# A change to a kernel

A Trainium2 kernel in raw Bass. Each change is traced through the code before it is run; then its result is given, and at the end why.

## The inputs

From the reference program:

~~~python
D_MODEL = 1024
BATCH = 1
SEQ = 1024
DEPTH = 2
NORM_EPS = 1e-6
D_FF = 4 * D_MODEL
QBLK = 128
NEG_INF = -1e30
FORCE_SCORE = 1e4
NUM_BUCKETS = 32
MAX_DISTANCE = 1024
LRU_WIDTH = D_MODEL // 2
LRU_BLOCKS = 8
LRU_BLOCK_DIM = LRU_WIDTH // LRU_BLOCKS
CONV_WIDTH = 4
LRU_C = 8.0
MLA_HEADS = 8
MLA_NOPE = 64
MLA_ROPE = 32
MLA_QK = MLA_NOPE + MLA_ROPE
MLA_V = 64
MLA_Q_RANK = 384
MLA_KV_RANK = 256
ROPE_THETA = 10000.0
HY_SPLITS = (LRU_WIDTH, LRU_WIDTH, MLA_Q_RANK, MLA_KV_RANK, MLA_ROPE)
HY_IN = sum(HY_SPLITS)
HY_OUT = LRU_WIDTH + MLA_HEADS * MLA_V
NSA_HEADS = 16
NSA_GROUPS = 2
NSA_HPG = NSA_HEADS // NSA_GROUPS
NSA_DK = 64
NSA_DV = 64
NSA_KV = NSA_GROUPS * NSA_DK
CMP_BLOCK = 32
CMP_STRIDE = 16
CMP_HIDDEN = 256
SLC_BLOCK = 64
SLC_TOPN = 8
WINDOW = 512
NSA_SPLITS = (NSA_HEADS * NSA_DK,) + (NSA_KV,) * 6 + (3 * NSA_HEADS,)
NSA_IN = sum(NSA_SPLITS)
NSA_OUT = NSA_HEADS * NSA_DV
N_EVEN = (DEPTH + 1) // 2
N_ODD = DEPTH // 2
~~~

The reference program's inputs, by name, type and shape:

~~~text
x: float32 [1, 1024, 1024]
rel_bias: float32 [32, 16]
norm_mix: float32 [2, 1024]
norm_mlp: float32 [2, 1024]
mlp_w1: float32 [2, 1024, 4096]
mlp_w2: float32 [2, 4096, 1024]
hy_w_in: float32 [1, 1024, 1696]
lru_conv_w: float32 [1, 4, 512]
lru_conv_b: float32 [1, 512]
lru_wa: float32 [1, 8, 64, 64]
lru_ba: float32 [1, 8, 64]
lru_wx: float32 [1, 8, 64, 64]
lru_bx: float32 [1, 8, 64]
lru_lambda: float32 [1, 512]
mla_q_norm: float32 [1, 384]
mla_kv_norm: float32 [1, 256]
mla_w_uq: float32 [1, 384, 768]
mla_w_ukv: float32 [1, 256, 1024]
mla_qn_q: float32 [1, 96]
mla_qn_k: float32 [1, 96]
hy_w_out: float32 [1, 1024, 1024]
nsa_w_in: float32 [1, 1024, 1840]
nsa_cmp_pos_k: float32 [1, 32, 64]
nsa_cmp_w1_k: float32 [1, 2048, 256]
nsa_cmp_w2_k: float32 [1, 256, 64]
nsa_cmp_pos_v: float32 [1, 32, 64]
nsa_cmp_w1_v: float32 [1, 2048, 256]
nsa_cmp_w2_v: float32 [1, 256, 64]
nsa_q_norm: float32 [1, 64]
nsa_k_norm: float32 [1, 3, 64]
nsa_w_out: float32 [1, 1024, 1024]
~~~

## The kernel

This version passes the check below. Parts that the changes do not touch are left out, as marked.

~~~python
from contextlib import ExitStack
import concourse.bass as bass
from concourse import mybir
F32 = mybir.dt.float32
F32R = mybir.dt.float32r
ALU = mybir.AluOpType
ACT = mybir.ActivationFunctionType
AX = mybir.AxisListType.X
P = 128
S = 1024
D = 1024
NT = S // P
KC = D // P
HALF = 512
# ... lines 15 to 26 left out
NCMP = 63
# ... lines 28 to 33 left out
RW = (WB + 1) * P
# ... lines 35 to 49 left out
M_PIECE = (P_MLP0, P_MLP1 - 4 + MLP_PIECES)
N_UP = 14
N_DOWN = 14
N_W = N_UP + N_DOWN
SUB_ORDER = (11, 12, 0, 1, 2, 3, 4, 5, 6, 7, 8, 9, 10, 13)
# ... lines 55 to 64 left out
def build_program(nc, xT, pieces, cst, sel, prm, gatew, relx, onehot, w1c, w2c, blkind, out):
    ctx = ExitStack()
    with ctx:
        base = (nc.sbuf_base + 63) // 64 * 64
        A0, A_W = 0, 14848
        B0 = A0 + A_W
        W0 = B0 + 16384
        G0 = W0 + 16384
        C0 = G0 + 4096
        def at(name, word, shape, dt=F32):
            return nc.alloc_sbuf_tensor_at(name, shape, dt, offset=base + 4 * word)
# ... lines 76 to 79 left out
        ps = ctx.enter_context(nc.psum_tensor("ps", [P, 8, HALF], F32))
# ... lines 81 to 102 left out
        xr1 = small("xr1", 8)
        xeps = small("xeps", 8)
        sm = small("sm", 32)
        gains = small("gains", 4)
        csm = small("csm", 16)
        cse = small("cse", 16)
        assert (top[0]) * 4 + base <= nc.sbuf_usable_end, (top[0] * 4 + base, nc.sbuf_usable_end)
# ... lines 110 to 115 stand in the diff
        xsq = at("xsq", G0, [P, 2, S])
        xacc = at("xacc", G0 + 2048, [P, S])
        xrs = at("xrs", A0 + 10240, [P, S])
        xdiag = at("xdiag", A0 + 8192, [P, NT, P])
        NA, ND, NU, NQ = ([at("%s%d" % (n, k), o, [P] + shape) for k, o in enumerate((o1, o2))]
                          for n, o1, o2, shape in (("nah", G0, A0 + 13312, [HALF]), ("ndh", G0 + 512, A0 + 13824, [4, P]),
                                                   ("nuh", G0 + 1024, A0 + 8192, [2, HALF]),
                                                   ("nqh", G0 + 2048, A0 + 12288, [2, HALF])))
        U_hi = at("U_hi", B0, [P, KC, S], F32R)
        U_lo = at("U_lo", B0 + 8192, [P, KC, S], F32R)
        W_hi = at("W_hi", W0, [P, 4, PIECE], F32R)
        W_lo = at("W_lo", W0 + 8192, [P, 4, PIECE], F32R)
        W_hi0 = at("W_hi0", B0 + 14336, [P, PIECE], F32R)
        U_lo2 = at("U_lo2", A0 + 8192, [P, 2, S], F32R)
        W_raw = at("W_raw", W0 + 8192, [P, 4, PIECE])
        RING = [A0 + 8192 + 1024 * i for i in range(4)] + [G0 + 1024 * i for i in range(3)]
        RH = [at("RH%d" % i, o, [P, HALF], F32R) for i, o in enumerate(RING)]
        RL = [at("RL%d" % i, o + HALF, [P, HALF], F32R) for i, o in enumerate(RING)]
        RT = [at("RT%d" % i, o + HALF, [P, HALF]) for i, o in enumerate(RING)]
        RAW = [at("RAW%d" % k, o, [P, 4, HALF]) for k, o in enumerate((A0 + 12288, W0 + 6144))]
        RAW8 = [at("RAW8_%d" % k, o, [P, KC, COLS]) for k, o in enumerate((A0 + 12288, W0 + 6144))]
        SH = [at("SH%d" % k, W0 + 2048 * k, [P, 4, HALF], F32R) for k in range(3)]
        SL = [at("SL%d" % k, W0 + 8192 + 2048 * k, [P, 4, HALF], F32R) for k in range(3)]
        HOA = [at("HOA%d" % k, A0 + 2048 * k, [P, 4, HALF]) for k in range(2)]
# ... lines 140 to 146 stand in the diff
        RHA = at("RHA", W0 + 4096, [P, 4, HALF])
        RHB = at("RHB", W0 + 12288, [P, 3, HALF])
        RHC = at("RHC", W0 + 13824, [P, HALF])
        U_raw = at("U_raw", B0 + 8192, [P, KC, S])
        U_rawh = at("U_rawh", B0, [P, KC, S])
        oh = at("oh", A0 + 11264, [33, ES_N + EW_N + 1120])
# ... lines 153 to 160 left out
        LX, LA, LI = ([at("%s%d" % (n, k), o + 1024 * j, [P, S]) for k, o in enumerate((G0, A0 + 4096))]
                      for j, n in enumerate(("xc", "lra", "lri")))
# ... lines 163 to 167 left out
        K = at("K", B0, [P, NT, MH, MQK])
        V = at("V", B0 + 6144, [P, NT, MH * MV])
        kvl_hi = at("kvl_hi", G0, [P, KVC, S], F32R)
        kvl_lo = at("kvl_lo", G0 + 2048, [P, KVC, S], F32R)
        ql_hi = at("ql_hi", B0 + 10240, [P, QRC, S], F32R)
        ql_lo = at("ql_lo", B0 + 13312, [P, QRC, S], F32R)
# ... lines 174 to 176 left out
        QK = [at("QK0", W0 + 4096, [P, 4, S]), at("QK1", B0 + 10240, [P, 4, S])]
        MX = [at("MX%d" % k, o, [P, S]) for k, o in enumerate([G0 + 1024 * k for k in range(4)] + [W0 + 1024 * k for k in range(3)])]
        MT = [at("MT%d" % k, o, [P, S]) for k, o in enumerate((W0 + 3072, W0 + 9216, W0 + 10240, W0 + 11264))]
        CM = at("CM", W0 + 8192, [P, S])
# ... lines 181 to 187 left out
        W1C = [at("W1C%d" % k, o, [P, 8, CMP_HID]) for k, o in enumerate((W0 + 4096, W0 + 12288, B0, W0 + 14336))]
        TP = [at("TP%d" % k, o, [P, NG, 16, NCMP]) for k, o in enumerate((A0 + 12288, B0 + 6144))]
        HCT = at("HCT", B0 + 8192, [P, 4, 2, NCMP])
# ... lines 191 to 193 left out
        CKN = at("CKN", W0 + 12288, [NCMP, NG, DK])
        CKD = at("CKD", W0 + 12416, [NCMP, NG, 2, DK])
        CKH = at("CKH", W0 + 12672, [P, NG, 2, DK], F32R)
        CV = at("CV", W0 + 12928, [DK + NCMP, NG, DK])
        CKL = at("CKL", W0 + 13056, [P, NG, 2, DK], F32R)
        KSS = at("KSS", B0, [P, NG, S], F32R)
        KS2 = at("KS2", B0 + 2048, [P, NG, S], F32R)
        KWS = at("KWS", B0 + 4096, [P, NG, S], F32R)
        KW2 = at("KW2", W0 + 8192, [P, NG, S], F32R)
        QHH = at("QHH", B0 + 6144, [P, 2, S], F32R)
        QLM = at("QLM", B0 + 8192, [P, 2, S], F32R)
        RSB = at("RSB", B0 + 10240, [P, 2, S])
        QHH2 = at("QHH2", W0 + 4096, [P, 2, S], F32R)
        QLM2 = at("QLM2", W0 + 6144, [P, 2, S], F32R)
        RSB2 = at("RSB2", W0 + 10240, [P, 2, S])
        RWB = at("RWB", B0 + 12288, [P, 4, RW])
        PT = [at("PT%d" % k, o, [P, S]) for k, o in enumerate((G0 + 3072, A0 + 12288, A0 + 13312, B0 + 14848))]
        PX = [at("PX%d" % k, o, [P, S]) for k, o in enumerate([W0 + 1024 * k for k in range(4)] + [G0 + 1024 * k for k in range(3)])]
        PW = [at("PW%d" % k, o, [P, RW]) for k, o in enumerate([W0 + RW * k for k in range(6)] + [G0 + RW * k for k in range(4)])]
# ... lines 213 to 216 left out
        SCO = at("SCO", W0 + 15864, [P, NT, NSEL])
        REP = at("REP", W0 + 15992, [P, NT, NSEL])
        M8 = at("M8", W0 + 16120, [P, NT, 8])
        CB = at("CB", W0 + 10240, [P, NG, HPG, CB_N])
        STQ = at("STQ", B0 + 10240, [P, 2, NT, 2, DK])
        PC = [at("PC%d" % k, W0 + 13312 + 512 * k, [P, 4, 2, DK]) for k in range(4)]
        PACC = [at("PACC%d" % k, o, [P, NT, NCMP]) for k, o in enumerate((B0 + 15872, W0 + 15360))]
# ... lines 224 to 228 left out
        hm_d = dram("hm_d", [P, KC, S])
        hid_d = dram("hid_d", [N_UP, P, 7, HALF])
# ... lines 231 to 270 left out
            def at(self, n):
                return self.sem, self.base + n
# ... lines 273 to 277 left out
        u_lod = Again(l_exp, 4)
        u_lop = Again(l_ix, 4)
        f_up = Again(l_aa, 4)
        f_copy = Again(l_t2, 4)
        f_hid = Again(l_mult, 4)
        f_relu = Again(l_b, 8)
        sq21 = Again(l_scan, 4)
        f_dn = Again(l_done, 4)
        f_ev = Again(m_g, 5)
        f_res = Again(m_hi, 5)
        q_hi = Again(m_lo, 5)
        q_lo = Again(m_rs, 1)
# ... lines 290 to 292 left out
        r_back = Again(sp_act, 1)
# ... lines 294 to 307 left out
        e_add, e_max, e_sub, e_exp, e_norm, e_mul, e_clamp, e_acc, e_gated, e_tpev, e_o = (
            sem("c_" + x) for x in "add max sub exp norm mul clamp acc gated tpev o".split())
        i_tpev, i_dve, i_mtrev, i_sv = (sem("imp_" + x) for x in "tpev dve mtrev saved".split())
        a_in = [sem("head_q_in0"), sem("head_q_in1")]
        r_in = [sem("head_bias_in0"), sem("head_bias_in1")]
        w_bias = [sem("window_bias_in0"), sem("window_bias_in1")]
        x_qk, x_max, x_exp, x_ri, x_nm, turned, x_cpa, x_cpv, x_pv, w_ev, x_ev = (
# ... lines 315 to 321 stand in the diff
        def sub_tile(b, i):
            if b == 2:
                c, t = ((0, T1), (1, T1), (2, T1), (3, T1), (6, T0), (7, T0), (4, T1))[i]
                return U_hi[:, c, t], U_lo[:, c, t]
            if i in (0, 1, 6):
                c = (2 * i if i < 2 else 4) + b
                return U_hi[:, c, T0], U_lo[:, c, T0]
            k, c = (i - 2) // 2, (i - 2) % 2 * 2 + b
            return SH[k][:, c, :], SL[k][:, c, :]
        def sub_raw(q, i):
            if q < 2:
                return HO[1 - q][i]
# ... lines 334 to 337 left out
            return (U_rawh, U_raw)[(i - 1) // 3][:, 5 + (i - 1) % 3, T1]
        def sub_no(L, q, i):
            return 95 * L + 7 * q + i + 1 - 3 * (q > 1)
        def sub_late(L, i):
            return q_lop, 3 * L + i - 3
        def sub_free(L, q, i):
            if q < 2:
                return f_up.at(7 * (14 * L + 13) + (1, 1, 2, 2, 3, 3, 4)[i])
            if q == 2:
                return f_up.at(7 * (14 * L + 14))
            return f_dn.at(14 * (14 * L + 2 * ((q - 3) // 2) + 1) + 2 * i + 2)
        def ring_free(L, n, i):
            if n == 0:
                return p_out.at(128 * L + 64 * (i // 6 + 1))
            if n <= N_UP:
                return f_up.at(7 * (14 * L + n - 1) + i + 1)
            return f_dn.at(14 * (14 * L + n - 15) + 2 * i + 2)
        def unit_ready(L, n, i):
            w = N_W * L + n
            return u_lod.at(5 * w + i + 1) if i < 5 else u_lop.at(2 * w + i - 4)
        def stored(L, u):
            return f_out[u % 2].at(32 * (6 * L + (5 if u == 13 else u // 2) + 1))
        def quarter(n, q):
            if n < N_UP:
                return RAW8[n % 2][:, q // 2 * 4:q // 2 * 4 + 4, q % 2 * P:(q % 2 + 1) * P]
            return RAW[n % 2][:, q, :].rearrange("p (k c) -> p k c", k=2)
        def ring(t, n):
            return t[:].rearrange("p (k c) -> p k c", k=4 if n < N_UP else 2)
        def units_in(L, n):
            return 16 * (14 * L + n // 2 + 1) + 16 * sum(m >= N_UP and m % 2 == n % 2 for m in range(n + 1)) + 16 * 7 * L
        def dram_piece(p):
            return p if p < P_IN1 else p - 4 + MLP_PIECES
        U_BANKS = ((4, 5, 6), (0, 1, 2))
# ... lines 371 to 406 left out
        M_NO = {x: n for n, x in enumerate(M_SEQ)}
# ... lines 408 to 486 left out
        NO = {x: n for n, x in enumerate(SEQ)}
# ... lines 488 to 504 left out
        def mlp_pe(pe, first_units, mm3, piece_read, pieces_read_now, sum_squares, spread, p0, layer):
            n0 = MLP_UNITS * layer
            k = 2 * layer + 1
# ... lines 508 to 522 left out
            def down(n, s):
                pe.wait_ge(hl, (n + n0) * 4 + 6)
                for dc in range(KC):
                    pe.wait_ge(dn_free, (n + n0) * 8 + dc + 1)
                    for k in range(4):
                        if s == 0 and dc == 0 and k % 2 == 0:
                            pe.wait_ge(ready, p0 + 3 + k // 2)
                        c = 4 * (k // 2) + 2 * (k % 2) + dc // 4
                        w = slice(HALF + dc % 4 * P, HALF + (dc % 4 + 1) * P)
                        last = mm3(ps[:, 4 + dc % 4, :], U_hi[:, c, w], U_lo[:, c, w], hid_hi[s][:, k, :], hid_lo[s][:, k, :],
                                   k == 0, k == 3)
                    last.then_inc(dn_ready, 1)
                    if s == 1 and dc == 7:
                        pieces_read_now(2, dn_ready, (n + n0) * 8 + 9)
                    if n == MLP_UNITS - 1 and layer == 0 and dc == 0:
                        sum_squares(2, 0)
                    if n == MLP_UNITS - 1 and layer == 0 and dc == 2:
                        spread(2, 0)
            def fast_up(u):
                gu = N_UP * layer + u
                for i in range(7):
                    b = U_BANKS[u % 2][PROD_BANK[i]]
                    pe.wait_ge(*unit_ready(layer, u, i))
                    if u == 0 and i in (1, 2, 4, 5):
                        pe.wait_ge(*s_slo.at(4 * layer + (1, 2, 0, 3, 4)[i - 1]))
                    if u == 1 and i == 0:
                        pe.wait_ge(up_free, 8 * layer + 12)
                    if i == 0 and u >= 2:
                        pe.wait_ge(*f_relu.at(gu - 1))
                    elif i == 1 and u >= 2:
                        pe.wait_ge(*f_hid.at(10 * (gu - 2) + 5))
                    elif i == 2:
                        pe.wait_ge(*f_copy.at(3 * gu + 1))
                    elif i == 3 and u >= 2:
                        pe.wait_ge(*f_hid.at(10 * (gu - 2) + 1))
# ... lines 558 to 564 stand in the diff
                                   k == 0 and i in (0, 1, 3), k == 3, i not in (0, 1, 3))
                    last.then_inc(f_up.sem, 1)
            def fast_down(d):
                gd, n = N_DOWN * layer + d, N_UP + d
                for i in range(7):
                    pe.wait_ge(*unit_ready(layer, n, i))
                    if d % 2 == 0:
                        pe.wait_ge(*q_lo.at(sub_no(layer, d + 1, min(i, 6 if d else 3))))
# ... lines 573 to 579 stand in the diff
                        pe.wait_ge(*f_ev.at(11 * (gd - 1)))
                    elif i == 1 and d:
                        pe.wait_ge(*f_ev.at(11 * (gd - 1) + 10))
                    elif i == 3 and d:
                        pe.wait_ge(*f_ev.at(11 * (gd - 1) + 7))
                    for m in range(2):
                        if i in (2, 4, 5, 6):
                            pe.wait_ge(*f_ev.at(11 * gd + EV[(0, 2, 1, 4)[(2, 4, 5, 6).index(i)]][m]))
# ... lines 588 to 592 left out
                        last.then_inc(f_dn.sem, 1)
# ... lines 594 to 603 left out
            for u in range(N_UP):
                fast_up(u)
            for d in range(N_DOWN):
                fast_down(d)
            pe.wait_ge(*f_ev.at(11 * N_DOWN * (layer + 1)))
            down(0, 0)
            down(1, 1)
        def mlp_act(act, layer):
            A = nc.scalar.activation
            L = layer
            def plain_relu(s, m):
                act.wait_ge(up_ready, (s + MLP_UNITS * L) * 4 + m + 1)
                A(PH[s][m][:], ps[:, m, :], ACT.Relu).then_inc(up_free, 1)
            def plain_square(s, m):
                act.wait_ge(up_free, (s + MLP_UNITS * L) * 4 + m + 5)
# ... lines 619 to 622 left out
            def comb_high(j):
# ... lines 624 to 626 left out
                if j == 3:
                    act.wait_ge(up_ready, (1 + MLP_UNITS * L) * 4 + 4)
                src = (H[:, 4:8, T1], H[:, 0:4, T0], H[:, 0:4, T1], H[:, 4:8, T0])[j]
                A(SH[j][:] if j < 3 else U_hi[:, 0:4, T1], src, ACT.Copy).then_inc(s_shi.sem, 1)
            def unit_high(n, i):
                w = N_W * L + n
# ... lines 633 to 637 left out
                src = ring(RT[i], n) if i in (1, 2) else quarter(n, (B11, None, None, B21, B12, B22, B11)[i])
                A(ring(RH[i], n), src, ACT.Copy).then_inc(u_hi.sem, 1)
            def put_aside(u, j):
                gu = N_UP * L + u
                act.wait_ge(*f_up.at(7 * gu + j + 1))
                if u:
                    act.wait_ge(*f_hid.at(10 * (gu - 1) + (1, 3, 5)[j]))
                A((CX, CW, CY)[j][:], ps[:, U_BANKS[u % 2][(0, 2, 0)[j]], :], ACT.Copy).then_inc(f_copy.sem, 1)
            def hidden_last(u):
                gu = N_UP * L + u
                act.wait_ge(*f_up.at(7 * gu + 7))
                if u:
                    act.wait_ge(*f_hid.at(10 * (gu - 1) + 8))
                A(H21[:], ps[:, U_BANKS[u % 2][0], :], ACT.Relu).then_inc(f_relu.sem, 1)
                act.wait_ge(*f_relu.at(gu + 1))
                A(H21[:], H21[:], ACT.Square).then_inc(sq21.sem, 1)
            def sub_high(q, i):
                if q == 0:
                    act.wait_ge(*f_hid.at(10 * (14 * L + 11) + 10))
                elif q == 1:
                    act.wait_ge(*f_hid.at(10 * (14 * L + 12) + 10))
# ... lines 659 to 680 left out
            for u in range(N_UP):
                for i in range(7):
                    if i < 3:
                        put_aside(u, i)
                    if i == 6:
                        if u == N_UP - 1:
                            sub_high(1, 6)
                        hidden_last(u)
                    if u == N_UP - 1 and i < 3:
# ... lines 690 to 692 left out
                    if u == N_UP - 1 and i >= 3:
# ... lines 694 to 697 left out
            for d in range(N_DOWN - 1):
                for i in range(7):
                    unit_high(N_UP + d + 1, i)
                    if d + 2 < N_DOWN:
                        sub_high(d + 2, i)
            for j in range(2):
                act.wait_ge(*p_in.at(64 * (L + 1)))
                A(U_hi[:, 4 * j:4 * j + 4, T1], U_raw[:, 4 * j:4 * j + 4, T1], ACT.Copy).then_inc(split_hi, 1)
            for s in range(2):
                act.wait_ge(*f_dn.at(14 * (14 * L + 13) + (8, 14)[s]))
                for m in range(4):
                    A(hid_hi[s][:, m, :], PHR[s][:, m, :], ACT.Copy).then_inc(hh, 1)
        def mlp_dve(dve, sum_first, norm_steps, layer):
            V_ = nc.vector
            n0 = MLP_UNITS * layer
            L = layer
            def comb_sum(j):
                A11, A12, A21, A22 = H[:, 0:4, T0], H[:, 4:8, T0], H[:, 0:4, T1], H[:, 4:8, T1]
# ... lines 716 to 721 left out
            def comb_low(j):
                dve.wait_ge(*s_shi.at(4 * L + j + 1))
                src = (H[:, 4:8, T1], H[:, 0:4, T0], H[:, 0:4, T1], H[:, 4:8, T0])[j]
                hi, lo = (SH[j][:], SL[j][:]) if j < 3 else (U_hi[:, 0:4, T1], U_lo[:, 0:4, T1])
                V_.tensor_tensor(lo, src, hi.bitcast(F32), ALU.subtract).then_inc(s_slo.sem, 1)
            def unit_low(n, i):
                w = N_W * L + n
                dve.wait_ge(*u_hi.at(7 * w + i + 1))
                if i == 2:
                    dve.wait_ge(*u_add.at(4 * w + 4))
                src = ring(RT[i], n) if i in (1, 2) else quarter(n, (B11, None, None, B21, B12)[i])
                V_.tensor_tensor(ring(RL[i], n), src, ring(RH[i], n).bitcast(F32),
                                 ALU.subtract).then_inc(u_lod.sem, 1)
            def hidden_out(u, j):
                gu = N_UP * L + u
# ... lines 737 to 749 stand in the diff
                dve.wait_ge(*sq21.at(gu + 1))
                dve.wait_ge(*f_hid.at(10 * gu + 6))
                V_.tensor_tensor(t[1], H21[:], t[6], ALU.add).then_inc(f_hid.sem, 1)
                V_.tensor_tensor(t[4], t[0], H21[:], ALU.subtract).then_inc(f_hid.sem, 1)
                dve.wait_ge(*f_hid.at(10 * gu + 7))
                V_.tensor_tensor(t[2], t[1], t[0], ALU.subtract).then_inc(f_hid.sem, 1)
                dve.wait_ge(*f_hid.at(10 * gu + 9))
                V_.tensor_tensor(t[5], t[3], t[2], ALU.subtract).then_inc(f_hid.sem, 1)
            def sub_low(q, i):
                dve.wait_ge(*q_hi.at(98 * L + 7 * q + i + 1))
                hi, lo = sub_tile(q % 3, i)
                V_.tensor_tensor(lo, sub_raw(q, i), hi.bitcast(F32), ALU.subtract).then_inc(q_lo.sem, 1)
            def collect(d, i):
                gd = N_DOWN * L + d
                c0, c1 = (4 if i in (1, 2, 4, 5) else 0) + 2 * (d % 2), T1 if i in (1, 4, 6) else T0
                b = down_bank(d, i)
                first = d == 0 and i in (0, 1, 2, 6)
                if i in (0, 1, 2, 4):
                    for m in range(2):
                        o = H[:, c0 + m, c1]
                        dve.wait_ge(*f_dn.at(14 * gd + 2 * i + m + 1))
                        if i == 4:
                            dve.wait_ge(*f_ev.at(11 * gd + EV[1][m]))
                        elif d >= 2:
                            dve.wait_ge(*f_ev.at(11 * (gd - 2) + EV[(3, 4, 5)[i]][m]))
                        if first:
                            V_.tensor_copy(o, ps[:, b[m], :]).then_inc(f_ev.sem, 1)
                        else:
                            V_.tensor_tensor(o, o, ps[:, b[m], :], ALU.add).then_inc(f_ev.sem, 1)
                    return
                o = H[:, c0:c0 + 2, c1]
                dve.wait_ge(*f_dn.at(14 * gd + 2 * i + 2))
                if i < 6:
                    dve.wait_ge(*f_ev.at(11 * gd + (2 if i == 3 else 6)))
                elif d >= 2:
                    dve.wait_ge(*f_ev.at(11 * (gd - 2) + 11))
                if first:
                    V_.tensor_copy(o, ps[:, b[0]:b[0] + 2, :]).then_inc(f_ev.sem, 1)
                else:
                    V_.tensor_tensor(o, o, ps[:, b[0]:b[0] + 2, :], ALU.add).then_inc(f_ev.sem, 1)
# ... lines 790 to 797 stand in the diff
                                 ).then_inc(hl, 1)
            comb_sum(0)
            comb_sum(1)
            comb_sum(2)
            comb_low(0)
            comb_sum(3)
            comb_low(1)
            for i in range(3):
                unit_low(0, i)
            comb_low(2)
            unit_low(0, 3)
            unit_low(0, 4)
            comb_low(3)
            for u in range(N_UP - 1):
                unit_low(u + 1, 0)
                if u:
                    hidden_sums(u - 1)
                for i in range(1, 3):
                    unit_low(u + 1, i)
                for i in range(3):
                    hidden_out(u, i)
# ... lines 819 to 836 stand in the diff
            dve.wait_ge(*q_lo.at(sub_no(L, 1, 3)))
            collect(0, 0)
            hidden_sums(N_UP - 1)
            dve.wait_ge(q_lop, 3 * (L + 1))
            for d in range(N_DOWN):
                for i in range(7):
                    if d == 1 and i == 0:
                        dve.wait_ge(*f_back.at(32 * (L + 1)))
                    if d or i:
                        collect(d, i)
                    if 1 <= i <= 5 and d + 1 < N_DOWN:
# ... lines 848 to 855 stand in the diff
                if d + 2 < N_DOWN:
                    sub_low(d + 2, 6)
            for m in range(4):
                hidden(1, m)
            def add_one(n, s, dc):
                cols = slice(s * HALF, (s + 1) * HALF)
                dve.wait_ge(dn_ready, (n + n0) * 8 + dc + 2)
                dve.wait_ge(dn_free, (n + n0) * 8 + dc + 4)
# ... lines 864 to 878 stand in the diff
            G_ = nc.gpsimd
            L = layer
            def unit_sums(n):
                w = N_W * L + n
                R = [quarter(n, k) for k in range(4)]
                pool.wait_ge(*u_in[n % 2].at(units_in(L, n)))
                pool.wait_ge(*ring_free(L, n, 1))
# ... lines 886 to 892 left out
                pool.wait_ge(*u_lod.at(5 * w + 1))
                G_.tensor_tensor(R[B11], R[B21], ring(RT[2], n), ALU.subtract).then_inc(u_add.sem, 1)
                pool.wait_ge(*u_add.at(4 * w + 4))
            def unit_low(n, i):
                w = N_W * L + n
                pool.wait_ge(*u_hi.at(7 * w + i + 1))
                G_.tensor_tensor(ring(RL[i], n), quarter(n, (B22, B11)[i - 5]), ring(RH[i], n).bitcast(F32), ALU.subtract
                                 ).then_inc(u_lop.sem, 1)
            def sub_low(i):
                pool.wait_ge(*q_hi.at(98 * L + 7 + i + 1))
                hi, lo = sub_tile(1, i)
                G_.tensor_tensor(lo, sub_raw(1, i), hi.bitcast(F32), ALU.subtract).then_inc(q_lop, 1)
            for n in range(N_W):
                unit_sums(n)
                unit_low(n, 5)
                if n == N_UP:
                    for i in range(4, 7):
                        sub_low(i)
                unit_low(n, 6)
            p0 = (P_MLP0, P_MLP1)[L]
            for j in range(2):
                pool.wait_ge(split_hi, p0 + 2 + j + 4)
                G_.tensor_tensor(U_lo[:, 4 * j:4 * j + 4, T1], U_raw[:, 4 * j:4 * j + 4, T1],
                                 U_hi[:, 4 * j:4 * j + 4, T1].bitcast(F32), ALU.subtract).then_inc(ready, 1)
        def mlp_sp(sp, load, layer):
            L = layer
            p0 = (P_MLP0, P_MLP1)[L]
            dma = nc.sync.dma_start
            def spill(half, c):
                cols = (T0, T1)[half]
                sp.wait_ge(o_added, 16 * L + 8 * half + c + 1)
                dma(hm_d[:, c, cols], H[:, c, cols]).then_inc(s_spill.sem, 16)
            def load_plain(j):
                sp.wait_ge(used, p0 + j - 3)
                dma(W_raw[:, (p0 + j) % 4, :], pieces[M_PIECE[L] + 2 * j]).then_inc(loaded[(p0 + j) % 4], 16)
            def load_unit(n):
                if n >= 2:
                    sp.wait_ge(*u_lod.at(5 * (N_W * L + n - 1)))
                    sp.wait_ge(*u_lop.at(2 * (N_W * L + n - 1)))
                if n < N_UP:
                    dma(RAW8[n % 2][:], pieces[M_PIECE[L] + 4 + 2 * n].rearrange("p (k c) -> p k c", k=KC)).then_inc(u_in[n % 2].sem, 16)
                    return
                d = n - N_UP
                for k in range(2):
                    src = pieces[M_PIECE[L] + 5 + 2 * SUB_ORDER[d // 2 * 2 + k]].rearrange("p (q j c) -> p q j c", q=4, j=2)
                    dma(RAW[n % 2][:, :, k * 256:(k + 1) * 256], src[:, :, d % 2, :]).then_inc(u_in[n % 2].sem, 16)
            def store_plain(s, m):
                sp.wait_ge(sq_ok, (s + MLP_UNITS * L) * 4 + m + 1)
                dma(hp_d[s, :, m, :], PH[s][m][:]).then_inc(p_out.sem, 16)
            def store_hidden(u):
                sp.wait_ge(*f_hid.at(10 * (14 * L + u) + 10))
                dma(hid_d[u][:, 0:4, :], HOA[u % 2][:]).then_inc(f_out[u % 2].sem, 16)
                dma(hid_d[u][:, 4:7, :], HOB[u % 2][:]).then_inc(f_out[u % 2].sem, 16)
            def load_sub(q):
                src = hid_d[SUB_ORDER[q]]
                sp.wait_ge(*stored(L, SUB_ORDER[q]))
                if q >= 4:
                    sp.wait_ge(*q_lo.at(sub_no(L, q - 2, 6)))
                else:
                    sp.wait_ge(*f_up.at(7 * (14 * L + 13) + (5 if q == 2 else 7)))
                if q % 2 == 0:
                    dma(RHA[:], src[:, 0:4, :]).then_inc(q_in[0].sem, 16)
                    dma(RHB[:], src[:, 4:7, :]).then_inc(q_in[0].sem, 16)
                else:
                    dma(RHC[:], src[:, 0, :]).then_inc(q_in[1].sem, 16)
# ... lines 958 to 967 stand in the diff
            spill(1, 0)
            spill(1, 1)
            load_plain(0)
            spill(1, 2)
            spill(1, 3)
            load_plain(1)
# ... lines 974 to 984 left out
            for u in range(N_UP):
# ... lines 986 to 989 left out
            load_unit(N_UP + 2)
# ... lines 991 to 993 left out
            for c in (2, 6):
                dma(H[:, c:c + 2, :], hm_d[:, c:c + 2, :]).then_inc(f_back.sem, 16)
            load_residual(0)
            load_residual(1)
            for d in range(N_DOWN):
                if d and N_UP + d + 2 < N_W:
# ... lines 1000 to 1009 stand in the diff
            for s in range(2):
                dma(PHR[s][:], hp_d[s]).then_inc(p_in.sem, 16)
        SP_COUNT = 27
        Z0 = 28
        ZE = 28
        def z0_freed(n):
# ... lines 1016 to 1026 left out
        def _(sp):
# ... lines 1028 to 1033 left out
            for p, piece in enumerate((0, 1, 4, 5, 6, 2, 3, 7, 8, 9, 10, 11)):
                if p >= 4:
                    sp.wait_ge(used, p - 3)
                if p == 1:
                    for k in (2, 3, 4):
# ... lines 1039 to 1041 left out
                        nc.sync.dma_start(H[:, c0:c1, :], xT[:, c0:c1, :]).then_inc(x_in[k], 16)
# ... lines 1043 to 1049 left out
                        sp.wait_ge(x_in[k], 16)
                nc.sync.dma_start(W_raw[:, p % 4, :], pieces[piece, :, :]).then_inc(loaded[p % 4], 16)
            sp.wait_ge(a_pv, M_STEP)
            sp.wait_ge(a_max, M_ALL)
            for p in (12, 13):
                load(0, p)
            mlp_sp(sp, load, 0)
# ... lines 1057 to 1063 stand in the diff
            nc.sync.dma_start(cs[:, C_REV:C_ROPE + 256], sel[:, :]).then_inc(const_in, 16)
            nc.sync.dma_start(blk_d[:, :, :], blkind[:, :, :]).then_inc(ki_in, 16)
            def load_w1(k):
                nc.sync.dma_start(W1C[k][:], w1c[:, k // 2, 8 * (k % 2):8 * (k % 2) + 8, :]).then_inc(w_in, 16)
            sp.wait_ge(used, P_KC1 + 1)
            load_w1(0)
            load_w1(1)
# ... lines 1071 to 1086 left out
            def load_window_bias(p):
                if p >= 2:
                    sp.wait_ge(x_max, 2 * NT * (p - 1))
                for hd in (2 * p, 2 * p + 1):
                    src = ew_d[hd:hd + 1, :]
                    src = bass.AP(src.tensor, src.offset, [[1, P], [1, RW]])
                    nc.sync.dma_start(RWB[:, hd % 4, :], src).then_inc(w_bias[p % 2], 16)
            def load_bias(hd):
                if hd >= 4:
                    sp.wait_ge(x_max, N_ALL // 2 + 2 * NT * (hd // 2 - 1))
                src = es_d[hd:hd + 1, :]
                src = bass.AP(src.tensor, src.offset, [[1, P], [1, S]])
                nc.sync.dma_start((RSB, RSB2)[hd // 2 % 2][:, hd % 2, :], src).then_inc(r_in[hd // 2 % 2], 16)
# ... lines 1100 to 1107 left out
            def save_q(p):
                for cnt, src, dst in ((t_hi, pair_high, qh_d), (t_lo, pair_low, ql_d)):
                    sp.wait_ge(cnt, 2 * p + 2)
                    for e in range(2):
                        nc.sync.dma_start(dst[2 * p + e], src(p)[DK * e:DK * e + DK].bitcast(F32)).then_inc(t_sv[p % 4], 16)
# ... lines 1113 to 1118 left out
            for b in range(P // 16):
                src = ec_d[0:1, 0:1, b:b + 1]
                nc.sync.dma_start(CB[16 * b:16 * b + 16].rearrange("p g h n -> p (g h) n")[:, :, 0:63],
                                  bass.AP(src.tensor, src.offset, [[70, 16], [1120, NH], [1, 63]])).then_inc(cb_in, 16)
# ... lines 1123 to 1391 left out
        def _(pe):
# ... lines 1393 to 1483 left out
            def z0_chunk(c):
# ... lines 1485 to 1488 left out
                for half, b, ks in project_cols(0, p, c % 2, lambda h: (2 * c + h) % 4, m_):
                    pe.wait_ge(*z0_freed(2 * c + half - 4))
                    for kc, (wh, wl, uh, ul) in enumerate(ks):
# ... lines 1492 to 1542 left out
            for t in range(NT):
                for j in range(2):
# ... lines 1545 to 1547 left out
                    elif n >= 4:
                        pe.wait_ge(*z0_freed(20 + n))
                    elif n >= 2:
# ... lines 1551 to 1616 left out
            def m_weigh(s):
# ... lines 1618 to 1620 left out
                elif s % 4 == 0:
# ... lines 1622 to 1693 left out
            pe.wait_ge(dn_free, 4 + 8 * MLP_UNITS - 3)
            first_units([z1_unit(t, P_IN1, t) for t in range(4)], z_ready, n_lo, KC * index(2, 0),
                        {2: lambda: sum_squares(2, 1), 7: lambda: spread(2, 1)})
            pe.wait_ge(dn_free, 4 + 8 * MLP_UNITS)
            first_units([z1_unit(t, P_IN1, t) for t in range(4, 7)], z_ready, n_lo, KC * index(2, 1))
            n = 7
            for p in (P_IN1, P_IN1 + 2, P_KC1, P_KV1, P_GATE1):
                pair = p not in (P_KC1, P_GATE1)
                pe.wait_ge(ready, p + 1 + pair)
                if p == P_KC1:
                    for c in range(2):
                        for half, b, ks in project_cols(0, p, c, lambda h: Z1_BANKS[(n + h) % 7]):
                            pe.wait_ge(z_evac, n + half - 6 + ZE)
                            for kc, (wh, wl, uh, ul) in enumerate(ks):
# ... lines 1708 to 1710 left out
                elif p == P_GATE1:
                    for half, b, ks in project_cols(0, p, 0, lambda h: Z1_BANKS[(n + h) % 7], GATES):
                        pe.wait_ge(z_evac, n + half - 6 + ZE)
                        for kc, (wh, wl, uh, ul) in enumerate(ks):
# ... lines 1715 to 1961 left out
        def _(act):
# ... lines 1963 to 1965 left out
            for k in range(2):
                c0, c1 = X_PARTS[k]
                act.dma_start(H[:, c0:c1, :], xT[:, c0:c1, :]).then_inc(x_in[k], 16)
            def square(k, half, c):
                q = index(k, half)
                if k == 2:
                    act.wait_ge(dn_free, 4 + 8 * (MLP_UNITS - 2 + half) + c + 1)
                    act.wait_ge(hl, 4 * MLP_UNITS + 2)
# ... lines 1974 to 1977 left out
                elif half:
                    act.wait_ge(n_acc, 7 * q)
                A(NQ[k == 2][:, c % 2, :], H[:, c, half * HALF:(half + 1) * HALF], ACT.Square).then_inc(n_sq, 1)
            def normed(k, half):
# ... lines 1982 to 1984 left out
                for c in range(KC):
                    act.wait_ge(n_uf, KC * (q - 1) + c + 1)
                    A(U_hi[:, c, cols], NU[1][:, c % 2, :] if k == 2 else H[:, c, cols], ACT.Copy).then_inc(n_hi, 1)
                    if k == 2 and half == 0 and c:
                        square(k, 1, c - 1)
            def norm(k):
# ... lines 1991 to 1995 left out
                if k == 2:
                    act.wait_ge(dn_free, 4 + 8 * MLP_UNITS)
                    act.dma_start(h_d[:, :, :], H[:]).then_inc(h_spill, 16)
# ... lines 1999 to 2001 left out
            for c in range(KC):
# ... lines 2003 to 2005 left out
                A(U_hi[:, c, :], H[:, c, :], ACT.Copy, scale=pr[:, G_MIX0 + c:G_MIX0 + c + 1]).then_inc(n_hi, 1)
                if c >= 2:
                    act.wait_ge(n_acc, c - 1)
                A(xsq[:, c % 2, :], H[:, c, :], ACT.Square).then_inc(n_sq, 1)
# ... lines 2010 to 2030 left out
            def z0_out(c):
                for half in range(2):
                    n = 2 * c + half
                    cols = slice(half * HALF, (half + 1) * HALF)
                    src = ps[:, n % 4, :]
                    act.wait_ge(z_ready, n + 1)
                    if c < 9:
                        z = qlat[:, c - 4, cols] if c < 7 else kvlat[:, c - 7, cols]
                        A(z, src, ACT.Copy).then_inc(z_evac, 1)
                        if c == 6:
                            act.wait_ge(m_acc, half + 1)
                        elif c == 7:
                            act.wait_ge(m_ssq, 1)
                        elif c == 8:
# ... lines 2045 to 2047 left out
                    elif c == 9:
                        A(krope[:, cols], ps[0:ROPE, n % 4, :], ACT.Copy).then_inc(z_evac, 1)
                    else:
                        if c == 13:
                            act.wait_ge(m_ssq, 2)
                        A(xg[:, c - 10, cols], src, ACT.Copy).then_inc(z_evac, 1)
# ... lines 2054 to 2187 left out
            for s in range(M_STEP + 1):
# ... lines 2189 to 2204 left out
                if c == 0:
                    act.wait_ge(a_t, M_NO["head", 3, 3] + 1)
                    act.dma_start(H[:, 4:8, :], xT[:, 4:8, :]).then_inc(h_in, 16)
# ... lines 2208 to 2213 left out
            act.dma_start(H[:, 0:4, :], xT[:, 0:4, :]).then_inc(h_in, 16)
# ... lines 2215 to 2219 left out
            for p in (P_IN1, P_IN1 + 2, P_KC1, P_KV1, P_GATE1):
                for t in range(4 if p == P_KC1 else 2 if p == P_GATE1 else NT):
# ... lines 2222 to 2229 left out
                    elif p == P_KC1:
                        A(KCV[:, t // 2, t % 2 * HALF:(t % 2 + 1) * HALF], ps[:, b, :], ACT.Copy).then_inc(z_evac, 1)
                    elif p == P_KV1:
# ... lines 2233 to 2370 left out
            act.dma_start(H[:, 0:4, :], h_d[:, 0:4, :]).then_inc(h_in, 16)
            act.dma_start(H[:, 4:8, :], h_d[:, 4:8, :]).then_inc(x_in[0], 16)
            norm(3)
            mlp_act(act, 1)
            for half in range(2):
                for dc in range(KC):
                    act.wait_ge(dn_free, 4 + 8 * (2 * MLP_UNITS - 2 + half) + dc + 1)
                    cols = slice(half * HALF, (half + 1) * HALF)
                    act.dma_start(out[:, dc, cols], H[:, dc, cols]).then_inc(out_done, 16)
            act.wait_ge(out_done, 16 * 2 * KC)
        @block.vector
        def _(dve):
# ... lines 2383 to 2407 left out
            def low(k, half, c):
                q, cols = index(k, half), slice(half * HALF, (half + 1) * HALF)
                dve.wait_ge(n_hi, KC * q + c + 1)
                V_.tensor_tensor(U_lo[:, c, cols], NU[1][:, c % 2, :] if k == 2 else H[:, c, cols], U_hi[:, c, cols].bitcast(F32),
                                 ALU.subtract).then_inc(n_lo, 1)
            def scaled(k, half, g0, c):
# ... lines 2414 to 2418 left out
                elif k != 2:
                    dve.wait_ge(*s_spill.at(128 * (2 * (k // 2) + half + 1)))
                V_.scalar_tensor_tensor(NU[1][:, c % 2, :] if k == 2 else H[:, c, cols], H[:, c, cols], pr[:, g0 + c:g0 + c + 1],
# ... lines 2422 to 2495 left out
            for c in range(KC):
                dve.wait_ge(n_hi, c + 1)
                V_.scalar_tensor_tensor(U_lo[:, c, :], H[:, c, :], pr[:, G_MIX0 + c:G_MIX0 + c + 1],
# ... lines 2499 to 2504 left out
                elif c:
# ... lines 2506 to 2640 left out
            def q_finish(k, part):
# ... lines 2642 to 2656 left out
                elif part == 1:
# ... lines 2658 to 2661 left out
                elif part == 2:
# ... lines 2663 to 2665 left out
                elif part == 3:
# ... lines 2667 to 2732 left out
            for s in range(M_STEP):
# ... lines 2734 to 2751 left out
                elif s < 12:
# ... lines 2753 to 2763 left out
            def add_out(k, n):
# ... lines 2765 to 2772 left out
                V_.tensor_tensor(H[:, c, cols], H[:, c, cols], ps[:, out_bank(n), :], ALU.add).then_inc(o_added, 1)
# ... lines 2774 to 2780 left out
            def compress_in(kv):
# ... lines 2782 to 2785 left out
                for g in range(NG):
                    src = T4[:, 2 * (1 - kv) + g, 0:1]
                    src = bass.AP(src.tensor, src.offset, [list(src.ap[0]), [2, 16], [16, NCMP]])
# ... lines 2789 to 2893 left out
                    V_.tensor_tensor(SCO[:], ps[:, rot("is", g), 0:NT * NSEL].rearrange("p (t n) -> p t n", t=NT), A_, ALU.mult
                                     ).then_inc(i_dve, 1)
# ... lines 2896 to 3132 left out
~~~

## The check

Each version is built for the chip and then run in the instruction-level simulator with its race detector on. The run must end, and the outputs must be finite and agree with the reference within bounds. A version can fail by a data race, a semaphore race, a deadlock, NaN or inf, wrong values, a read of memory that it has not written, or a refusal by the build. The simulator fills memory that was never written with NaN and refuses most reads of bytes that still belong to an earlier tile.

## Change 1, to the kernel above

~~~diff
--- before.py
+++ after.py
@@ -110,6 +110,7 @@
         ident = cs[:, C_ID:C_ID + P]
         causal = cs[:, C_CAUS:C_CAUS + P]
         reverse = cs[:, C_REV:C_REV + P]
+        T0, T1 = slice(0, HALF), slice(HALF, S)
         H = at("H", A0, [P, KC, S])
         hid_hi = [at("hid_hi0", A0 + 8192, [P, 4, HALF], F32R), at("hid_hi1", G0, [P, 4, HALF], F32R)]
         hid_lo = [at("hid_lo0", A0 + 10240, [P, 4, HALF], F32R), at("hid_lo1", G0 + 2048, [P, 4, HALF], F32R)]
@@ -140,7 +141,8 @@
         HOB = [at("HOB%d" % k, A0 + 4096 + 2048 * k, [P, 3, HALF]) for k in range(2)]
         HO = [[HOA[k][:, i, :] if i < 4 else HOB[k][:, i - 4, :] for i in range(7)] for k in range(2)]
         CX, CW, CY, H21 = [at(n, W0 + 14336 + 512 * k, [P, HALF]) for k, n in enumerate(("CX", "CW", "CY", "H21"))]
-        RES = [at("RES%d" % k, o, [P, S]) for k, o in enumerate((W0 + 14336, W0 + 15360, A0 + 12288, A0 + 13312))]
+        RES = [at("RES%d" % k, W0 + 14336 + 1024 * k, [P, 2, HALF]) for k in range(2)]
+        RES += [at("RES%d" % (k + 2), B0 + 8192 * k, [P, KC, S])[:, 6:8, T0] for k in range(2)]
         PH = [[at("PH%d_%d" % (h, m), o, [P, HALF]) for m, o in enumerate(x)]
               for h, x in enumerate(([A0 + 8192 + 1024 * m for m in range(4)], [G0 + 3072, G0 + 3584, A0 + 14336, G0 + 2048]))]
         PHR = [at("PHR%d" % h, o, [P, 4, HALF]) for h, o in enumerate((W0 + 4096, W0 + 12288))]
@@ -315,7 +317,6 @@
             sem("attn_" + x) for x in "qk max exp rinv gated turned copy_act copy_dve pv window_out out".split())
         block = ctx.enter_context(nc.Block())
         MLP_UNITS = 2
-        T0, T1 = slice(0, HALF), slice(HALF, S)
         U_SIDE = (((U_hi[:, 0:4, T0]), (U_lo[:, 0:4, T0])), (SH[0], SL[0]), (SH[1], SL[1]),
                   (U_hi[:, 4:8, T0], U_lo[:, 4:8, T0]), (SH[2], SL[2]), (U_hi[:, 0:4, T1], U_lo[:, 0:4, T1]),
                   (U_hi[:, 4:8, T1], U_lo[:, 4:8, T1]))
@@ -558,7 +559,7 @@
                     elif i == 4:
                         pe.wait_ge(*f_copy.at(3 * gu + 3))
                     elif i == 6:
-                        pe.wait_ge(*f_hid.at(10 * gu + 3))
+                        pe.wait_ge(*f_hid.at(10 * gu + (3 if u < 13 else 2)))
                     for k in range(4):
                         w = slice(k * P, (k + 1) * P)
                         last = mm3(ps[:, b, :], RH[i][:, w], RL[i][:, w], U_SIDE[i][0][:, k, :], U_SIDE[i][1][:, k, :],
@@ -573,7 +574,7 @@
                     if d == 0 and i > 3:
                         pe.wait_ge(*sub_late(layer, i))
                     if d == 0 and i == 0:
-                        pe.wait_ge(*f_hid.at(10 * (14 * layer + 13) + 5))
+                        pe.wait_ge(*f_hid.at(10 * (14 * layer + 13) + 4))
                     if d == 1 and i == 0:
                         pe.wait_ge(*f_relu.at(14 * layer + 14))
                     if i == 0 and d >= 2:
@@ -737,13 +738,23 @@
                 o = HO[u % 2][(0, 6, 3)[j]]
                 dve.wait_ge(*f_up.at(7 * gu + (4, 5, 6)[j]))
                 dve.wait_ge(*f_copy.at(3 * gu + (1, 2, 3)[j]))
-                if j == 0 and 2 <= u and u != 13:
+                if j == 0 and 2 <= u:
                     dve.wait_ge(*stored(L, u - 2))
-                elif u == 13:
-                    dve.wait_ge(*q_lo.at(sub_no(L, 0, (0, 6, 3)[j])))
                 V_.tensor_tensor(o, ps[:, U_BANKS[u % 2][(1, 0, 2)[j]], :], (CX, CW, CY)[j][:], ALU.add).then_inc(f_hid.sem, 1)
                 dve.wait_ge(*f_hid.at(10 * gu + 2 * j + 1))
                 V_.scalar_tensor_tensor(o, o, 0.0, o, ALU.max, ALU.mult).then_inc(f_hid.sem, 1)
+            def last_out(j):
+                gu = N_UP * L + 13
+                dve.wait_ge(*f_up.at(7 * gu + (4, 5, 6)[j]))
+                dve.wait_ge(*f_copy.at(3 * gu + (1, 2, 3)[j]))
+                c = (CX, CW, CY)[j][:]
+                V_.tensor_tensor(c, ps[:, U_BANKS[1][(1, 0, 2)[j]], :], c, ALU.add).then_inc(f_hid.sem, 1)
+            def last_square(j):
+                gu = N_UP * L + 13
+                c = (CX, CW, CY)[j][:]
+                dve.wait_ge(*q_lo.at(sub_no(L, 0, (0, 6, 3)[j])))
+                dve.wait_ge(*f_hid.at(10 * gu + (1, 2, 4)[j]))
+                V_.scalar_tensor_tensor(HO[1][(0, 6, 3)[j]], c, 0.0, c, ALU.max, ALU.mult).then_inc(f_hid.sem, 1)
             def hidden_sums(u):
                 gu = N_UP * L + u
                 t = HO[u % 2]
@@ -790,8 +801,8 @@
             def add_residual(j):
                 c = (0, 1, 4, 5)[j]
                 dve.wait_ge(*r_back.at(64 * L + 32 * (j // 2 + 1)))
-                dve.wait_ge(*f_ev.at(11 * (14 * L + 13)))
-                V_.tensor_tensor(H[:, c, :], H[:, c, :], RES[j][:], ALU.add).then_inc(f_res.sem, 1)
+                o = H[:, c, :].rearrange("p (a n) -> p a n", a=2)
+                V_.tensor_tensor(o, o, RES[j][:, :, :], ALU.add).then_inc(f_res.sem, 1)
             def hidden(s, m):
                 dve.wait_ge(hh, 8 * L + 4 * s + m + 1)
                 V_.tensor_tensor(hid_lo[s][:, m, :], PHR[s][:, m, :], hid_hi[s][:, m, :].bitcast(F32), ALU.subtract
@@ -819,18 +830,22 @@
                     if i < 2:
                         unit_low(u + 1, i + 3)
             hidden_sums(N_UP - 2)
-            for i in range(3):
+            for i in range(2):
                 unit_low(N_UP, i)
                 sub_low(0, 2 * i)
-                if i < 2:
-                    sub_low(0, 2 * i + 1)
-            hidden_out(N_UP - 1, 0)
+                sub_low(0, 2 * i + 1)
+            last_out(0)
+            unit_low(N_UP, 2)
+            sub_low(0, 4)
+            last_out(1)
+            last_square(0)
             sub_low(0, 5)
+            last_out(2)
             sub_low(0, 6)
-            hidden_out(N_UP - 1, 1)
+            last_square(1)
             unit_low(N_UP, 3)
             sub_low(1, 0)
-            hidden_out(N_UP - 1, 2)
+            last_square(2)
             for i in range(1, 4):
                 sub_low(1, i)
             unit_low(N_UP, 4)
@@ -848,8 +863,6 @@
                         unit_low(N_UP + d + 1, i - 1)
                     if i and d + 2 < N_DOWN:
                         sub_low(d + 2, i - 1)
-                    if d == N_DOWN - 1 and i < 4:
-                        add_residual(i)
                     if d == N_DOWN - 1 and i in (4, 5):
                         hidden(0, 2 * (i - 4))
                         hidden(0, 2 * (i - 4) + 1)
@@ -864,15 +877,21 @@
                 V_.tensor_tensor(H[:, dc, cols], H[:, dc, cols], ps[:, 4 + dc % 4, :], ALU.add
                                  ).then_inc(dn_free, 1)
             def add(n, s, sum_first=None):
+                add_residual(0)
+                add_residual(1)
                 for dc in range(KC):
+                    if dc in (0, 1, 4, 5):
+                        dve.wait_ge(*f_res.at(4 * L + (1, 2, 0, 0, 3, 4)[dc]))
                     add_one(n, s, dc)
+                    if dc in (2, 3):
+                        add_residual(dc)
                     if sum_first and dc:
                         sum_first(2, dc - 1)
             dve.wait_ge(*f_ev.at(11 * N_DOWN * (L + 1)))
-            dve.wait_ge(*f_res.at(4 * (L + 1)))
             add(MLP_UNITS - 2, 0, None if layer else sum_first)
             if layer:
-                add(MLP_UNITS - 1, 1)
+                for dc in range(KC):
+                    add_one(MLP_UNITS - 1, 1, dc)
             else:
                 norm_steps(2, G_MIX1, lambda dc: add_one(MLP_UNITS - 1, 1, dc))
         def mlp_pool(pool, split_one, layer):
@@ -958,10 +977,8 @@
                     dma(U_rawh[:, 5:8, T1], src[:, 1:4, :]).then_inc(q_in[1].sem, 16)
                     dma(U_raw[:, 5:8, T1], src[:, 4:7, :]).then_inc(q_in[1].sem, 16)
             def load_residual(j):
-                if j == 2:
-                    sp.wait_ge(*u_lod.at(5 * (N_W * L + N_W - 1)))
-                    sp.wait_ge(*u_lop.at(2 * (N_W * L + N_W - 1)))
-                dma(RES[j][:], hm_d[:, (0, 1, 4, 5)[j], :]).then_inc(r_back.sem, 16)
+                src = hm_d[:, (0, 1, 4, 5)[j], :].rearrange("p (a n) -> p a n", a=2)
+                dma(RES[j][:, :, :], src).then_inc(r_back.sem, 16)
             for c in range(KC):
                 spill(0, c)
             sp.wait_ge(*s_spill.at(128 * (2 * L + 1)))
@@ -1000,10 +1017,10 @@
                     load_unit(N_UP + d + 2)
                 if d + 4 < N_DOWN:
                     load_sub(d + 4)
+            sp.wait_ge(*q_lo.at(95 * (L + 1)))
+            sp.wait_ge(*f_dn.at(14 * (14 * L + 12)))
             load_residual(2)
             load_residual(3)
-            sp.wait_ge(*q_lo.at(95 * (L + 1)))
-            sp.wait_ge(*f_dn.at(14 * (14 * L + 12)))
             for j in range(2):
                 dma(U_raw[:, 4 * j:4 * j + 4, T1], pieces[M_PIECE[L] + 1 + 2 * j].rearrange("p (c n) -> p c n", c=4)).then_inc(p_in.sem, 16)
             sp.wait_ge(*p_out.at(128 * (L + 1)))
@@ -1057,7 +1074,7 @@
             sp.wait_ge(hl, 2 + 8)
             sp.wait_ge(*u_lod.at(5 * N_W))
             sp.wait_ge(*u_lop.at(2 * N_W))
-            sp.wait_ge(*f_res.at(4))
+            sp.wait_ge(*f_res.at(2))
             with sp.Fori(0, 2) as t:
                 for j in range(4):
                     load(t, P_IN1 + j)
~~~

### Trace

**1. Inventory, in diff order.**
- `T0, T1` move up, above the buffer list.
- `RES0/1` keep W0+14336 and W0+15360, now shaped `[P, 2, HALF]`. `RES2/3` leave A0+12288 for chunks 6 and 7, columns T0, of B0 and B0+8192.
- PE: the `f_hid` thresholds for u=13 change from 3 to 2 (i=6), and from 5 to 4 (d=0, i=0).
- DVE: `hidden_out` for u=13 splits into `last_out` and `last_square`, with the sum kept in CX/CW/CY.
- DVE: `add_residual` loses its `f_ev` wait and moves into `add`, with `f_res` waits at dc 0, 1, 4, 5. The layer-1 tail calls `add_one` directly.
- SP: `load_residual` loses its j==2 waits. Loads 2 and 3 follow the `q_lo` 95(L+1) and `f_dn` waits. The later wait becomes `f_res.at(2)`.

**2. Names and shapes.** `T0` is bound before the RES list uses it, and T1's later users see the same slices. `RES[2]` is an access pattern `[P, 2, 512]` with row step S. `RES[j][:, :, :]` has three dims in both kinds. `H[:, c, :].rearrange("p (a n) -> p a n", a=2)` gives `[P, 2, 512]`, and so does the DRAM source. Index a=0 means T0 on both sides, so the values line up. The RES names are unique. B0+8192 plus 8192 words ends at W0, so nothing overruns. Every operand is fp32 and starts at partition 0.

**3. New `f_hid` numbering for u=13.** Executed order: `last_out(0)`=1, `last_out(1)`=2, `last_square(0)`=3, `last_out(2)`=4, `last_square(1)`=5, `last_square(2)`=6. `last_square` waits for `(1, 2, 4)[j]`, exactly the sum of its own j. `hidden_sums(13)` waits for 6, by which time t[0], t[6] and t[3] are all squared. It then adds 7 to 10, so the per-unit total stays 10 and layer 1's base is intact.

**4. PSUM banks.** `last_out(j)` reads `U_BANKS[1][(1, 0, 2)[j]]`, that is banks 1, 0, 2. `hidden_last` reads bank 0, the result of product 6. Does PE overwrite bank 0 too early? It waits for 10·gu+2, which is `last_out(1)`, the reader of bank 0; `put_aside(2)`, the other bank-0 reader, is covered by `f_copy.at(3 * gu + 3)` at i=4. At d=0, i=0 the wait for 4 means all three sums are out. `f_relu` at d=1 still guards bank 0. The other PE uses of `f_hid` name gu-2, at most u=11, with the old numbering.

**5. Data in CX/CW/CY.** `last_out` waits for `f_copy` 1, 2, 3, so ACT's write is complete before the in-place add. The old code wrote the sum to HO[1] and squared it there; the new one computes max(c,0)·c into the same HO[1] entries 0, 6, 3. `HO[1]` still holds unit 11, which `sub_raw(0, i)` reads. `last_square` waits for `q_lo` at 95L+1, 95L+7 and 95L+4, each after both the high and low split of that entry: `sub_low` waits for `q_hi` first. `sub_low(0, 0..6)` keeps its order, so those numbers name the right entries.

**6. The removed u != 13 test.** `hidden_out` now runs only for u=0..12, so `stored(L, u-2)` is called for at most unit 10. For u=13 the old code did not wait for a store either. `stored` counts six units of each parity, with 13 in sixth place, so unit 11 is never stored.

**7. Can RES0/1's load overtake the longer life of CX/CW/CY?** Lines 991 to 993 are left out. The printed `load_unit(N_UP + 2)` waits for `u_lod` of unit N_UP, whose fifth increment is DVE's `unit_low(N_UP, 4)`. DVE is a strict FIFO, and that instruction follows `last_square(2)`. In addition `hidden_sums` waits for `f_hid` 6 before it reads. H21's reader lies later, as before the change. The H[:, 2:4] reload, issued ahead of RES0, overwrites HOA1 (A0+2048), unit 13's store source, and `store_hidden` waits for `f_hid` 10, so a correct reload implies that all squares are done.

**8. Deadlock in the new DVE order.** `last_out(0)` needs `f_up` 7·gu+4; PE products 0 to 3 need unit 13's lows (done in the loop), copies by ACT, and `f_hid` of unit 11. `sub_low(0, 4)` needs SH[1] free at `f_up` +3. `last_out(2)` needs product 5, which needs Pool's unit 13 low. Only product 6 needs `last_out(1)`, and nothing before `last_out(1)` needs product 6. The old order made it wait for `sub_low(0, 6)` as well. No cycle appears in printed lines; ACT's order at u=13 is left out.

**9. RES2/3's new home: earlier users.** Chunks 6 and 7 of T0 hold side 3 during the up units, then `sub_tile(2, 4)` and `(2, 5)` for q=2, 5, 8, 11. For q=12 and 13 the T0 chunks are 0, 2, 4 and 1, 3, 5. SP waits for `q_lo` 95(L+1) (the writes) and `f_dn.at(14 * (14L + 12))`, which is d=0..11 complete, including the reads of q=11. `down` reads T1 only, and the odd raws in `U_rawh` and `U_raw` lie in T1. The region is therefore idle.

**10. RES2/3: later writers.** In layer 0 `norm(2)` writes U_hi and U_lo T0. ACT's copy waits for `n_uf`, raised by DVE after `add`, where dc=5 waited for `f_res` 4. U_lo is written by DVE later than that. SP's next loads touch W_raw (W0+8192 up), which overlaps RES0/1 only, and `f_res.at(2)` covers exactly those; PHR1 is covered by `hl` 10.

**11. Addition order.** `f_ev` 11·14·(L+1) is waited for before `add`, replacing the dropped wait. Residuals 0 and 1 come first; dc=0 and 1 wait for 4L+1 and 4L+2. Residuals 2 and 3 follow dc=2 and 3; dc=4 and 5 wait for 4L+3 and 4L+4. Chunks 2, 3, 6, 7 got their residual through `f_back`. The T1 halves are added after all four. ACT's square follows `dn_free`, hence the residual.

**12. `r_back` at 32.** Could a piece of RES2 count toward RES0/1's 32? All four loads share one semaphore, and completion is not FIFO. In the old code too, RES2 was issued with no wait on RES0's completion before DVE's wait for 32. The Trainium skill's DMA page warns that such a shared count can pass early, so this remains a risk by that warning. RES0/1 are issued before the whole d loop, and twelve down units separate them from RES2; the change widens that gap.

**13. A0+12288 vacated.** NQ[1] there is written by ACT after `dn_free`. Does Pool's last read of RAW[0] (unit 26) precede it? PE's `unit_ready(26, 6)` waits for `u_lop`, then `f_dn`, `f_ev` and `dn_free` chain to ACT. Ordered without the dropped waits.

**14. Weighing.** No certain fault was found. The riskiest new access is the RES2/3 DMA into U_hi/U_lo chunks 6 and 7, closed by `sp.wait_ge(*f_dn.at(14 * (14 * L + 12)))` and the `q_lo` wait. The residual risks are the left-out lines and the shared `r_back` count. The forecast is a pass.

Verdict before the run: it passes the check (chance of passing: 88 in 100).

### Result

The version passed the check.

## Why change 1 passed

A near version failed with a data race:

~~~text
RaceCondition: Single-core race (core 0)
READ(RES2_135) without proper synchronization with prior op WRITE(nqh1_86) which is Activation instruction #737, but this READ is only synchronized with Activation instructions through #736.
Prior Instruction I-20394 : ACT Activation wait:S[mlp_hid_lo]>=10 out=[dt.float32@nqh1_86_set:[[1024, 128], [1, 512]]] in=[dt.float32@H_70_set:[[8192, 128], [1, 512]], 0, 1, 0] func=ActivationFunctionType.Square  update:S[norm_sq]++1
[cut]
~~~

From that version to this one (the hunks that bear on the fault; 4 others are left out):

~~~diff
--- before.py
+++ after.py
@@ -141,5 +142,6 @@
         HO = [[HOA[k][:, i, :] if i < 4 else HOB[k][:, i - 4, :] for i in range(7)] for k in range(2)]
         CX, CW, CY, H21 = [at(n, W0 + 14336 + 512 * k, [P, HALF]) for k, n in enumerate(("CX", "CW", "CY", "H21"))]
-        RES = [at("RES%d" % k, o, [P, S]) for k, o in enumerate((W0 + 14336, W0 + 15360, A0 + 12288, A0 + 13312))]
+        RES = [at("RES%d" % k, W0 + 14336 + 1024 * k, [P, 2, HALF]) for k in range(2)]
+        RES += [at("RES%d" % (k + 2), B0 + 8192 * k, [P, KC, S])[:, 6:8, T0] for k in range(2)]
         PH = [[at("PH%d_%d" % (h, m), o, [P, HALF]) for m, o in enumerate(x)]
               for h, x in enumerate(([A0 + 8192 + 1024 * m for m in range(4)], [G0 + 3072, G0 + 3584, A0 + 14336, G0 + 2048]))]
@@ -1018,8 +1018,8 @@
                 if d + 4 < N_DOWN:
                     load_sub(d + 4)
+            sp.wait_ge(*q_lo.at(95 * (L + 1)))
+            sp.wait_ge(*f_dn.at(14 * (14 * L + 12)))
             load_residual(2)
             load_residual(3)
-            sp.wait_ge(*q_lo.at(95 * (L + 1)))
-            sp.wait_ge(*f_dn.at(14 * (14 * L + 12)))
             for j in range(2):
                 dma(U_raw[:, 4 * j:4 * j + 4, T1], pieces[M_PIECE[L] + 1 + 2 * j].rearrange("p (c n) -> p c n", c=4)).then_inc(p_in.sem, 16)
@@ -1075,5 +1075,5 @@
             sp.wait_ge(*u_lod.at(5 * N_W))
             sp.wait_ge(*u_lop.at(2 * N_W))
-            sp.wait_ge(*f_res.at(4))
+            sp.wait_ge(*f_res.at(2))
             with sp.Fori(0, 2) as t:
                 for j in range(4):
~~~

The risky place is the interleaving in `add`. `add_residual(2)` and `add_residual(3)` now follow dc=2 and dc=3, while ACT's `square(2, 0, c)` starts once `dn_free` counts chunk c and `hl` reaches 4 * 2 + 2 = 10. Its output is `NQ[1]`, at A0+12288, 2 x 512 words.

The near version kept `RES2` on exactly those 1024 words. ACT could write chunk 0's square after `add_one` of dc=0, before DVE read `RES2`. The message names that pair: READ of `RES2`, WRITE of `nqh1` by a Square waiting for `mlp_hid_lo` >= 10.

What keeps this version right is `RES += [at("RES%d" % (k + 2), B0 + 8192 * k, [P, KC, S])[:, 6:8, T0] for k in range(2)]`. Those columns are last used by sub-tile q=11, so both loads now follow `sp.wait_ge(*q_lo.at(95 * (L + 1)))` and `sp.wait_ge(*f_dn.at(14 * (14 * L + 12)))`, twelve down units of 14 increments. The piece loads that follow touch `RES0/1` only, hence `f_res.at(2)`.

The deciding rule, that a write and a read of the same bytes on two engines need a wait, comes from the message. That ACT's later copy into `U_hi` comes after `RES2/3` are read is likely; the increment of `n_uf` is not printed.

The trace in hindsight. The forecast was right. Steps 9 and 10 decided it: the new home is idle when loaded and is not rewritten before dc=5 has waited for `f_res` 4. Step 13 saw that `NQ[1]` lies on A0+12288 but tested it only against Pool's read of `RAW[0]`, so it missed why the old home could not stay.

Step 4 is false in "`put_aside(2)`, the other bank-0 reader": `put_aside(0)` reads bank 0 as well, `U_BANKS[1][0]`, covered by `f_copy.at(3 * gu + 1)` at i=2.

Step 7 relies in part on the unprinted place of the last `store_hidden`, step 8 on ACT's order at u=13, step 10 on the increment of `n_uf`. The pass settles these for the simulator. Step 12's shared `r_back` count stays open on a chip (not run). Step 12 does not show that "the change widens that gap": the old `RES2` load waited for `u_lod` and `u_lop` of the last unit but one, while the new one waits for `f_dn` 14 * (14L + 12) and a `q_lo` count.

To carry over. When a residual add is moved in among steps whose semaphore releases another engine, check each buffer it still has to read against everything that engine writes after the release, as `RES2` against `NQ[1]` here. If the buffer is moved, check the last reader and the next writer of its new bytes.
